# A change to a kernel

A Trainium2 kernel in raw Bass. Each change is traced through the code before it is run; then its result is given, and at the end why.

## The inputs

From the reference program:

~~~python
D_MODEL = 1024
BATCH = 1
SEQ = 512
DEPTH = 1
DEC_BATCH = 1
DEC_SEQ = 64
PAST_LEN = 256
CHUNK = 64
QBLOCK = 128
HEAD_DIM = 64
A_HEADS = 8
A_KV_HEADS = 2
IDX_HEADS = 8
IDX_DIM = 64
B_HEADS = 4
TOPK_MAX = 256
D_FF = -(-8 * D_MODEL // (3 * 256)) * 256
ROPE_THETA = 10000.0
EPS = 1e-6
A_WIDTH = A_HEADS * HEAD_DIM
A_KV_WIDTH = A_KV_HEADS * HEAD_DIM
IDX_Q_WIDTH = IDX_HEADS * IDX_DIM
B_QK_WIDTH = B_HEADS * 2 * HEAD_DIM
B_V_WIDTH = B_HEADS * 2 * HEAD_DIM
IN_SPLITS = (A_WIDTH, A_KV_WIDTH, A_KV_WIDTH, IDX_Q_WIDTH, IDX_DIM, IDX_HEADS,
             B_QK_WIDTH, B_QK_WIDTH, B_V_WIDTH, D_MODEL, D_MODEL)
IN_COLS = sum(IN_SPLITS)
SPLIT_POINTS = tuple(sum(IN_SPLITS[:i + 1]) for i in range(len(IN_SPLITS) - 1))
IDX_SCALE = (IDX_HEADS * IDX_DIM) ** -0.5
ATTN_SCALE = HEAD_DIM ** -0.5
kernel_name = 'hybrid_dsa_diff_stream_encoder_step'
_drawn_inputs = setup_inputs
def setup_inputs(seed: int = 0) -> dict:
    key = jax.random.key(seed)
    ks = jax.random.split(key, 32)
    D = D_MODEL
    def nrm(k, shape, scale):
        return jax.random.normal(k, shape, jnp.float32) * scale
    return {
        'x_prompt': nrm(ks[0], (BATCH, SEQ, D), 1.0),
        'x_sample': nrm(ks[1], (DEC_BATCH, DEC_SEQ, D), 1.0),
        'cache_a_k': nrm(ks[2], (DEPTH, DEC_BATCH, PAST_LEN, A_KV_HEADS, HEAD_DIM), 1.0),
        'cache_a_v': nrm(ks[3], (DEPTH, DEC_BATCH, PAST_LEN, A_KV_HEADS, HEAD_DIM), 1.0),
        'cache_idx_k': nrm(ks[4], (DEPTH, DEC_BATCH, PAST_LEN, IDX_DIM), 1.0),
        'cache_b_k': nrm(ks[5], (DEPTH, DEC_BATCH, PAST_LEN, B_HEADS, 2, HEAD_DIM), 1.0),
        'cache_b_v': nrm(ks[6], (DEPTH, DEC_BATCH, PAST_LEN, B_HEADS, 2 * HEAD_DIM), 1.0),
        'c_prompt': nrm(ks[7], (BATCH, D), 1.0),
        'c_sample': nrm(ks[8], (DEC_BATCH, D), 1.0),
        'w_ada': nrm(ks[9], (DEPTH, D, 6 * D), 0.5 * D ** -0.5),
        'b_ada': nrm(ks[10], (DEPTH, 6 * D), 0.02),
        'g_pre_mix': 1.0 + nrm(ks[11], (DEPTH, D), 0.05),
        'g_post_mix': 1.0 + nrm(ks[12], (DEPTH, D), 0.05),
        'g_pre_ffn': 1.0 + nrm(ks[13], (DEPTH, D), 0.05),
        'g_post_ffn': 1.0 + nrm(ks[14], (DEPTH, D), 0.05),
        'w_in': nrm(ks[15], (DEPTH, D, IN_COLS), D ** -0.5),
        'lam_q1': nrm(ks[16], (DEPTH, HEAD_DIM), 0.1),
        'lam_k1': nrm(ks[17], (DEPTH, HEAD_DIM), 0.1),
        'lam_q2': nrm(ks[18], (DEPTH, HEAD_DIM), 0.1),
        'lam_k2': nrm(ks[19], (DEPTH, HEAD_DIM), 0.1),
        'w_o_a': nrm(ks[20], (DEPTH, A_WIDTH, D), A_WIDTH ** -0.5),
        'w_o_b': nrm(ks[21], (DEPTH, B_V_WIDTH, D), B_V_WIDTH ** -0.5),
        'w_out': nrm(ks[22], (DEPTH, D, D), D ** -0.5),
        'w_gate': nrm(ks[23], (DEPTH, D, D_FF), D ** -0.5),
        'w_up': nrm(ks[24], (DEPTH, D, D_FF), D ** -0.5),
        'w_down': nrm(ks[25], (DEPTH, D_FF, D), D_FF ** -0.5),
    }
def setup_inputs(seed=0):
    import zlib
    import numpy as np
    out = dict(_drawn_inputs(seed))
    spreads = {}
    factors = {'g_post_mix': 3.707, 'g_pre_ffn': 2.902, 'g_post_ffn': 3.882}
    for name, (base, spread) in spreads.items():
        noise = np.random.default_rng([zlib.crc32(name.encode()), seed]).standard_normal(out[name].shape)
        drawn = base * np.exp(spread * noise) if base else spread * noise
        out[name] = __import__('jax').numpy.asarray(drawn.astype(out[name].dtype))
    for name, factor in factors.items():
        out[name] = (out[name] * factor).astype(out[name].dtype)
    return out
~~~

## The kernel

This version passes the check below. Parts that the changes do not touch are left out, as marked.

~~~python
import math
from contextlib import ExitStack
import numpy as np
import concourse.bass as bass
from concourse import mybir
F32 = mybir.dt.float32
F32R = mybir.dt.float32r
ALU = mybir.AluOpType
ACT = mybir.ActivationFunctionType
AX = mybir.AxisListType
P = 128
D = 1024
KC = D // P
NS, NP_ = 64, 512
T = NS + NP_
HALF = T // 2
PAST = 256
KEYS = PAST + T
# ... lines 19 to 21 left out
AW, AKV, IQ, IH = 512, 128, 512, 8
BW = 512
TOPK_P, TOPK_S = min(256, NP_ // 4), min(256, (PAST + NS) // 4)
VW = AKV + BW
VWI = VW + IH
# ... lines 27 to 33 left out
NEG = -1e30
# ... lines 35 to 37 left out
NKEY = [PAST + NS, P, 2 * P, 3 * P, 4 * P]
NMOV = [max(n, 256) for n in NKEY]
NBLK = [-(-n // P) for n in NKEY]
# ... lines 41 to 43 left out
MBOFF = [sum(NKEY[:i]) for i in range(5)]
NG = 8
NU = NG * 5
# ... lines 47 to 52 stand in the diff
            3: [("ka", 0), ("qa", 0)], 4: [("qa", 1)], 5: [("qa", 2)], 6: [("qa", 3)], 7: [("ga", 0)]}[g]
RES_POOL = (2, 5)
RES_DVE = (0, 1, 3, 4, 6, 7)
# ... lines 56 to 64 stand in the diff
    ch += [("gb", 0)]
    for d in range(KC):
        for name in ("ga", "gb"):
            ch += [(name, d + 1)] if d + 1 < KC else []
        ch += [("wo", d)]
    return ch
CH = plan()
C_OUT = len(CH)
# ... lines 73 to 106 stand in the diff
        nonlocal s, rounds
        s += [("topk",) + r for r in rounds[:k]]
# ... lines 109 to 114 left out
    last = project(("kb", 0), [])
    last = project(("qb", 0), last)
    topk(3)
    last = project(("kb", 1), last)
# ... lines 119 to 134 left out
    waiting = last
    for u in range(NU + 3):
# ... lines 137 to 150 left out
        waiting = []
        for part, half in ((fill[u][:cut], 0), (fill[u][cut:], 1)):
# ... lines 153 to 166 left out
def build(nc, a, o):
    with ExitStack() as ctx:
        base = -(-nc.sbuf_base // 64) * 64
        at = {"x": base}
        def sb(name, shape, dt=F32, where=None):
            n = int(np.prod(shape[1:])) * 4
            off = where
            if where is None:
                off = at["x"]
                at["x"] += -(-n // 32) * 32
            assert off + n <= nc.sbuf_usable_end, name
            return nc.alloc_sbuf_tensor_at(name, shape, dt, offset=off), off + n
        cos, _ = sb("cos", [P, T])
        sin, _ = sb("sin", [P, T])
        off_cos, off_sin = base, base + T * 4
        off_cs = at["x"]
        cstat, _ = sb("cstat", [P, KC * 4 + P - 4], F32R)
        cs4 = cstat[:, 0:KC * 4].rearrange("p (k f) -> p k f", f=4)
        row, _ = sb("row", [P, 512])
        ident, _ = sb("ident", [P, P])
        ones, _ = sb("ones", [P, P])
        ada, _ = sb("ada", [P, 48, 2])
        bada, _ = sb("bada", [P, 48, 2])
        gains, _ = sb("gains", [P, 4, KC])
        gs, _ = sb("gs", [P, 2, KC, 2])
        gg, _ = sb("gg", [P, 2, KC, 2])
        ct, _ = sb("ct", [P, KC, 2])
        cf, _ = sb("cf", [P, KC, 2])
        hmask, _ = sb("hmask", [P, 2])
        wis, _ = sb("wis", [P, 5, IH])
        lam, _ = sb("lam", [P, 3])
        eps, _ = sb("eps", [P, 1])
        mx, _ = sb("mx", [P, NU, 2])
        nmx, _ = sb("nmx", [P, NU, 2])
        esum, _ = sb("esum", [P, NU, 2])
        rsum, _ = sb("rsum", [P, NU, 2])
        nlr, _ = sb("nlr", [P, 20])
        osq, _ = sb("osq", [P, 20])
        orms, _ = sb("orms", [P, 20])
        top8, _ = sb("top8", [P, 8])
        scratch, _ = sb("scratch", [P, 1])
        t4, _ = sb("t4", [P, 4, 4])
        raw_off = at["x"]
        raw, _ = sb("raw", [P, RAW, 1024])
        rawd, _ = sb("rawd", [P, 2, BLK_DOWN * P], where=raw_off)
        off_whi = at["x"]
        whi, _ = sb("whi", [P, RING, 1024], F32R)
        off_wlo = at["x"]
        wlo, _ = sb("wlo", [P, RING, 1024], F32R)
# ... lines 216 to 221 left out
        hl, _ = sb("hl", [P, KC, T], F32R)
        ymix, _ = sb("ymix", [P, KC, T], where=h_off)
        xres, _ = sb("xres", [P, KC, T], where=h_off + KC * T * 4)
# ... lines 225 to 229 left out
        oT, _ = sb("oT", [P, KC, T], F32, A0)
        ki, e = sb("ki", [P, 2, 2, KEYS], F32R, n)
        ob, _ = sb("ob", [P, 20, P], F32, n)
# ... lines 233 to 238 left out
        wv_h, n = sb("wv_h", [P, KC, VWI], F32R, e)
        wv_l, n = sb("wv_l", [P, KC, VWI], F32R, n)
        n = max(n, pe_)
        v_off = n
        vt, n = sb("vt", [P, 7, VWI], F32, n)
# ... lines 244 to 249 stand in the diff
        ro, n = sb("ro", [P, 2, KEYS], F32, n)
        on, n = sb("on", [P, P], F32, n)
        assert n <= nc.sbuf_usable_end, n
        raw0, n = sb("raw0", [P, RAW0, 1024], F32, A0)
        assert n <= e
        sq0, n = sb("sq0", [P, KC, T], F32, e)
        assert n <= v_off
        xt, n = sb("xt", [P, KC, T], F32, v_off)
# ... lines 258 to 276 left out
        x1, _ = sb("x1", [P, KC, T], F32, A0)
# ... lines 278 to 283 left out
        acc1, _ = sb("acc1", [P, T], F32, off_cs)
        acc2, _ = sb("acc2", [P, T], F32, off_cs)
# ... lines 286 to 288 left out
        ft, _ = sb("ft", [P, T], F32, off_cos)
        sg, _ = sb("sg", [P, T], F32, off_sin)
        rms3, _ = sb("rms3", [P, T], F32, off_cos)
        sq2, _ = sb("sq2", [P, KC, T], F32, h_off + KC * T * 4)
        rstd3, _ = sb("rstd3", [P, T], F32, off_sin)
# ... lines 294 to 301 left out
        def sem(name):
            return ctx.enter_context(nc.semaphore(name))
# ... lines 304 to 306 left out
        raw_in = [sem(f"raw_in{i}") for i in range(RAW)]
# ... lines 308 to 313 left out
        vp_out, vs_out = sem("vp_out"), sem("vs_out")
        y_out = sem("y_out")
# ... lines 316 to 322 stand in the diff
        pj_act = sem("pj_act")
        pj_dve = sem("pj_dve")
# ... lines 325 to 329 left out
        mod_ready, zs_ready, zc_ready, rope_o, rope_hi, rope_lo = sem("mod_ready"), sem("zs_ready"), sem("zc_ready"), sem("rope_o"), sem("rope_hi"), sem("rope_lo")
# ... lines 331 to 346 left out
        def tile(who, *names):
            for name in names:
                tile_of[name] = len(takers)
            takers.append(who)
# ... lines 351 to 379 left out
        def pj_free(pe, n):
            if n >= 2:
                who = takers[n - 2]
                pe.wait_ge(pj_act if who == "A" else pj_dve, taken(n - 2, who))
        SPANS = ((1, 0, NS), (0, NS, T))
        def two(ap):
            return ap.rearrange("p (a b) -> p a b", a=2)
# ... lines 387 to 398 stand in the diff
            if c < N_ADA0:
                eng.wait_ge(raw0_in[c % RAW0], 16 * (c // RAW0 + 1))
            else:
                eng.wait_ge(raw_in[raw_slot(c)], 16 * ((c - N_ADA0) // RAW + 1))
        def raw_of(c):
            return raw0[:, c % RAW0, :] if c < N_ADA0 else raw[:, raw_slot(c), :]
        def wait_used(eng, c, turns=None, chunks=0):
            if c >= C_DN:
                d, k = divmod(c - C_DN, 2)
                if k == 0:
                    eng.wait_ge(down_used, d + 1)
                    return
                tile = T_DN + d
            elif c >= C_GU:
                tile = T_GU + c - C_GU
            elif c >= C_OUT:
                tile = T_OUT + c - C_OUT
            elif CH[c][0] == "ada":
                eng.wait_ge(ada_used, c + 1)
                return
            elif CH[c][0] == "wo":
                tile = tile_of[("ob", CH[c][1])]
            else:
# ... lines 422 to 434 stand in the diff
        def q_of(c):
            name, j = c
            if name == "qi":
# ... lines 438 to 440 left out
        def rope_dst_free(eng, c):
            name, j = c
            if name == "kb":
                if j < 2:
                    eng.wait_ge(pj_full, full(tile_of[("v", 1)]))
                else:
                    eng.wait_ge(qk_ready, 5 * (j - 1))
            elif name == "qb":
                if j >= 2:
                    eng.wait_ge(qk_ready, 5 * (j - 1))
            elif name == "ka":
                eng.wait_ge(qk_ready, 15)
            elif name == "qa":
                eng.wait_ge(qk_ready, 5 * (3 + j))
# ... lines 455 to 461 left out
        def _(sp):
            def load(c):
                if c < N_ADA0:
                    if c >= RAW0:
                        sp.wait_ge(w_lo_dve, c - RAW0 + 1)
                    sp.dma_start(raw_of(c), a["w_ada"][c]).then_inc(raw0_in[c % RAW0], 16)
                    return
                if c >= N_ADA0 + RAW:
                    wait_lo(sp, c - RAW)
# ... lines 471 to 482 stand in the diff
            def load_keys(k):
                r = ROPE_AT[k]
                if r >= 2:
                    sp.wait_ge(rope_hi, r - 1)
                    sp.wait_ge(rope_lo, r - 1)
                    if ROPES[r - 2] in KT_AT:
                        sp.wait_ge(k_out[KT_AT[ROPES[r - 2]]], 16)
                sp.dma_start(ro[:, r % 2, 0:PAST], a["cache_k"][KT_AT[k]]).then_inc(cache_in[KT_AT[k]], 16)
            sp.dma_start(ct[:, :, :], a["cT"]).then_inc(c_in, 16)
            for h in range(2):
                sp.dma_start(xt[:, 4 * h:4 * h + 4, :], a["xT"][:, 4 * h:4 * h + 4, :]).then_inc(x_in, 16)
            for c in range(N_ADA0 + 3):
                load(c)
                if c == 1:
                    for dst, src in ((ident, "ident"), (bada, "bada"), (gains, "gains"), (lamv, "lamv"),
                                     (hmask, "hmask")):
                        sp.dma_start(dst[...], a[src]).then_inc(misc_in, 16)
            sp.dma_start(cos[:, :], a["cos"]).then_inc(trig_in, 16)
# ... lines 501 to 510 stand in the diff
                        for out_sem in (vp_out, vs_out, *k_out):
                            sp.wait_ge(out_sem, 16)
                    if k >= RAW_A:
                        sp.wait_ge(a_lo, k - RAW_A + 1)
                    sp.dma_start(rawa[:, k % RAW_A, :], a["w_ada"][N_ADA0 + k]).then_inc(rawa_in[k % RAW_A], 16)
                if c - 2 > AT[KTILES[0]] and c - 2 < C_OUT and CH[c - 2] in KT_AT:
                    load_keys(CH[c - 2])
            wait_used(sp, AT[("gb", KC - 1)])
            sp.dma_start(xres[:, :, :], a["xT"]).then_inc(xres_in, 16)
            with sp.Fori(0, (C_DN - C_OUT - 4) // (2 * RAW)) as i:
                for k in range(2 * RAW):
                    c = C_OUT + 4 + k
                    sp.wait_ge(w_lo, i * (2 * RAW) + lo_count(c - RAW))
                    sp.dma_start(raw[:, raw_slot(c), :], a["w_s"][bass.ds(i * (2 * RAW) + (S_OUT + 4 + k), 1)]
                                 .rearrange("a p n -> p (a n)")).then_inc(raw_in[raw_slot(c)], 16)
            sp.wait_ge(w_lo, lo_count(C_DN - 1))
            for k in range(2):
                sp.dma_start(rawd[:, k, :], a["w_d"][k]).then_inc(down_in[k], 16)
            with sp.Fori(0, KC - 1) as i:
                for k in range(2):
                    sp.wait_ge(w_lo, i * 2 + (lo_count(C_DN + k)))
                    sp.dma_start(rawd[:, k, :], a["w_d"][bass.ds(i * 2 + (2 + k), 1)]
                                 .rearrange("a p n -> p (a n)")).then_inc(down_in[k], 16)
            for kc in RES_ORDER:
                wait_x1(sp, 1, kc)
                sp.dma_start(o["yT"][kc], x1[:, kc, :]).then_inc(y_out, 16)
            sp.wait_ge(y_out, 16 * KC)
            sp.wait_ge(vp_out, 16)
            sp.wait_ge(vs_out, 16)
            for s in k_out:
                sp.wait_ge(s, 16)
        @block.scalar
# ... lines 543 to 557 stand in the diff
            act.wait_ge(c_silu, 1)
            act.activation(cs4[:, :, 0:2], cf[:, :, :], ACT.Copy).then_inc(c_hi, 1)
# ... lines 560 to 562 left out
            for c in range(RING):
                hi(c)
            def rows(n):
# ... lines 566 to 568 left out
                act.activation(row[0:4, :], lg[0:4, n % 2, :], ACT.Copy).then_inc(ada_sb, 1)
            def rms(tile, dst, n):
                act.wait_ge(pj_full, full(tile))
                act.wait_ge(consts, 3)
# ... lines 573 to 592 stand in the diff
                n, r = tile_of[c], ROPE_AT[CH[c]]
                act.wait_ge(pj_full, full(n))
                if r == 0:
# ... lines 596 to 602 stand in the diff
                act.wait_ge(rope_o, r + 1)
                rope_dst_free(act, name)
                if name in KT_AT:
# ... lines 606 to 608 left out
                    dst = kz_of(name)
# ... lines 610 to 612 left out
                else:
                    act.activation(q_of(name)[0], ro[:, r % 2, PAST:KEYS], ACT.Copy).then_inc(rope_hi, 1)
            def gate(name, d):
# ... lines 616 to 619 left out
                act.activation(two(gates[d % 2][:, 0 if name == "ga" else 1, :]), pj_view(n), ACT.Sigmoid)\
                   .then_inc(pj_act, 1)
            ix = 0
            sets = 0
            for s in SCHED:
                if s[0] == "end":
                    c = s[1]
                    if CH[c] in ROPE_AT:
# ... lines 628 to 636 stand in the diff
                    blk = 2 if t == 0 else 2 + t
                    act.activation(two(vt[:, blk, :]), pj[tile_of[("v", t)] % 2][:, :, 0:VH], ACT.Copy)\
                       .then_inc(pj_act, 1)
                    act.wait_ge(pj_act, taken(tile_of[("v", t)], "A"))
                    if t == 0:
                        act.dma_start(o["v_s"], vt[0:NS, 2, 0:VW]).then_inc(vs_out, 16)
                elif s[0] == "idx":
# ... lines 644 to 650 left out
                elif s[0] == "exp":
# ... lines 652 to 656 left out
                    for m in range(2):
                        src = lg[:, m, 0:NKEY[t]] if diff else ee[:, u % 3, m, 0:NKEY[t]]
# ... lines 659 to 675 left out
            def hi_ada(k):
                if k >= N_ADA - N_ADA0:
                    return
                act.wait_ge(rawa_in[k % RAW_A], 16 * (k // RAW_A + 1))
                if k >= RING_A:
                    act.wait_ge(ada_used, N_ADA0 + k - RING_A + 1)
                act.activation(ahi[:, k % RING_A, :], rawa[:, k % RAW_A, :], ACT.Copy).then_inc(a_hi, 1)
            for kc in (0, 1, 2, 4, 5, 6, 7, 3):
                if kc == 3:
# ... lines 685 to 691 stand in the diff
            for d in range(KC):
# ... lines 693 to 702 stand in the diff
                else:
                    hi_ada(4 * d + RING_A)
# ... lines 705 to 711 stand in the diff
                act.activation(two(ymix[:, d, :]), pj_view(n), ACT.Copy).then_inc(pj_act, 1)
            act.activation(scratch[:, 0:1], eps[:, 0:1], ACT.Sqrt)
# ... lines 714 to 724 stand in the diff
            act.wait_ge(rstd_ready, 2)
            rms(tile_of["stat2"], rms1, 2)
            for kc in range(KC):
                act.wait_ge(hf_ready, KC + kc + 1)
                act.activation(hh2[:, kc, :], hf1[:, kc, :], ACT.Copy).then_inc(h_hi, 1)
            def hi_down(d, k):
                act.wait_ge(down_in[k], 16 * (d + 1))
                wait_used(act, C_DN + 2 * d + k - 2)
                act.activation(dhi[k][:, :], rawd[:, k, :], ACT.Copy).then_inc(w_hi, 1)
            def gu(i, t0, n_tiles):
                for t in range(t0, t0 + n_tiles):
# ... lines 736 to 739 left out
                    act.activation(two(sg[:, :]), pj_view(n), ACT.Silu).then_inc(pj_act, 1)
                    if t == FC - 1:
                        hi_down(0, 0)
                    for k in range(2):
                        c = C_GU + 2 * t + k + RING
                        if c < C_DN:
                            act.wait_ge(raw_in[raw_slot(c)], i * 32 + 16 * ((c - N_ADA0) // RAW + 1))
# ... lines 747 to 749 left out
                    act.activation(fh[:, bass.ds(i * 3 + t, 1), :].rearrange("p a n -> p (a n)"),
                                   ft[:, :], ACT.Copy).then_inc(f_hi, 1)
# ... lines 752 to 764 left out
        def _(pool):
            pool.memset(cstat[:, :].bitcast(F32), 0.0).then_inc(consts, 1)
            pool.memset(ones[:, :], 1.0).then_inc(consts, 1)
            pool.memset(eps[:, :], EPS).then_inc(consts, 1)
            def lo(c):
# ... lines 770 to 781 stand in the diff
                pool.wait_ge(sq_ready, kc + 1)
                pool.wait_ge(acc_ready, kc - 1)
                pool.tensor_tensor(acc0[:, :], acc0[:, :], sq0[:, kc, :], ALU.add).then_inc(acc_ready, 1)
# ... lines 785 to 791 stand in the diff
                    ins = pool.tensor_scalar(hf[:, c0:c1], xr[:, c0:c1], gs[:, n, kc, w:w + 1], ada[:, sh + kc, w:w + 1],
                                             ALU.mult, ALU.add)
                ins.then_inc(hf_ready, 1)
            for kc in range(KC):
                pool.wait_ge(xr_pool, kc + 1)
# ... lines 797 to 818 stand in the diff
                            pool.wait_ge(rope_lo, r - 1)
                            if ROPES[r - 2] in KT_AT:
                                pool.wait_ge(k_out[KT_AT[ROPES[r - 2]]], 16)
                        pool.tensor_tensor(ro[:, r % 2, PAST:KEYS], zc[:, :], zs[:, :], ALU.add).then_inc(rope_o, 1)
                elif s[0] == "v" and s[1] == 1:
                    pool.wait_ge(pj_act, taken(tile_of[("v", 1)], "A"))
# ... lines 825 to 835 stand in the diff
            pool.wait_ge(gg_ready, 4)
            def y_tile(n, d, acc, sq):
# ... lines 838 to 842 left out
                pool.wait_ge(pj_act, taken((T_OUT, T_DN)[n] + d, "A"))
                for w, c0, c1 in SPANS:
                    ins = pool.tensor_scalar(ymix[:, d, c0:c1], ymix[:, d, c0:c1], gg[:, n, d, w:w + 1], 1.0, ALU.mult,
                                             ALU.mult)
                ins.then_inc(y_scaled, 1)
            def residual(n, rstd, x):
                pool.wait_ge(y_scaled, (n + 1) * KC)
                for i, kc in enumerate(RES_POOL):
                    pool.tensor_tensor(ymix[:, kc, :], ymix[:, kc, :], rstd[:, :], ALU.mult).then_inc(yr_ready, 1)
                    pool.wait_ge(yr_ready, n * len(RES_POOL) + i + 1)
# ... lines 853 to 861 stand in the diff
            pool.wait_ge(mod_ready, 4)
            pool.wait_ge(rstd_ready, 3)
            for kc in range(KC):
# ... lines 865 to 869 left out
                if kc in (0, 3):
                    own = RES_POOL[kc // 3]
                    pool.tensor_tensor(xr1[:, own, :], x1[:, own, :], rstd2[:, :], ALU.mult).then_inc(xr_pool, 1)
            def gu_lo(i, t0, n_tiles):
                for t in range(t0, t0 + n_tiles):
                    for k in range(2):
                        c = C_GU + 2 * t + k + RING
                        if c < C_DN:
                            pool.wait_ge(raw_in[raw_slot(c)], i * 32 + 16 * ((c - N_ADA0) // RAW + 1))
                            pool.wait_ge(w_hi, i * 6 + (c + 1))
                            wait_used(pool, c - RING, i, 6)
                            pool.tensor_tensor(wlo[:, slot(c), :], raw[:, raw_slot(c), :],
                                               whi[:, slot(c), :].bitcast(F32), ALU.subtract).then_inc(w_lo, 1)
# ... lines 883 to 905 left out
        def _(v):
            chain = [0]
            def link(ins):
                chain[0] += 1
                ins.then_inc(dve, 1)
                v.wait_ge(dve, chain[0])
# ... lines 912 to 914 left out
            def ada_columns(n):
                v.wait_ge(ada_cols, n + 1)
                link(v.tensor_copy(t4[:, :, :], tb[:, 0:16].rearrange("p (a b) -> p a b", a=4)))
                dst = ada[:, 4 * n:4 * n + 4, :]
                link(v.tensor_tensor(dst, t4[:, :, 0:2], t4[:, :, 2:4], ALU.add))
                v.tensor_tensor(dst, dst, bada[:, 4 * n:4 * n + 4, :], ALU.add).then_inc(ada_done, 1)
            def lo(c):
                wait_raw(v, c)
                v.wait_ge(w_hi, c + 1)
                v.tensor_tensor(wlo[:, slot(c), :], raw_of(c), whi[:, slot(c), :].bitcast(F32), ALU.subtract)\
                 .then_inc(w_lo_dve, 1)
# ... lines 926 to 930 left out
            for c in range(N_ADA0):
# ... lines 932 to 935 left out
                if c == C_STAT0 - 1:
                    v.wait_ge(pj_act, taken(tile_of["stat0"], "A"))
# ... lines 938 to 940 left out
            def gain_scale(n, sc):
                for w in range(2):
                    v.scalar_tensor_tensor(out=gs[:, n, :, w], in0=ada[:, sc:sc + KC, w], scalar=1.0,
                                           in1=gains[:, 2 * n, :], op0=ALU.add, op1=ALU.mult).then_inc(mod_ready, 1)
            gain_scale(0, KC)
            def modulated_lo(n, hf, hi_, lo_, kc):
                v.wait_ge(h_hi, n * KC + kc + 1)
                v.tensor_tensor(lo_[:, kc, :], hf, hi_[:, kc, :].bitcast(F32), ALU.subtract).then_inc(h_lo, 1)
# ... lines 949 to 965 stand in the diff
                    v.wait_ge(a_hi, k + 1)
                    v.tensor_tensor(alo[:, k % RING_A, :], rawa[:, k % RAW_A, :], ahi[:, k % RING_A, :].bitcast(F32),
                                    ALU.subtract).then_inc(a_lo, 1)
# ... lines 969 to 985 stand in the diff
                v.wait_ge(rope_hi, r + 1)
                if name in KT_AT:
                    dst = kz_of(name)
                    for m in range(2):
                        ins = v.scalar_tensor_tensor(out=dst[:, 1, m, :], in0=ro[:, r % 2, :], scalar=hmask[:, m:m + 1],
                                                     in1=dst[:, 0, m, :].bitcast(F32), op0=ALU.mult, op1=ALU.subtract)
                    ins.then_inc(rope_lo, 1)
                else:
                    qh, ql = q_of(name)
                    v.tensor_tensor(ql, ro[:, r % 2, PAST:KEYS], qh.bitcast(F32), ALU.subtract).then_inc(rope_lo, 1)
# ... lines 996 to 999 left out
                v.tensor_copy(oT[:, j, 0:NS], pj[tile % 2][:, 1, 0:NS]).then_inc(pj_dve, 1)
# ... lines 1001 to 1009 stand in the diff
                    take_out(s[2])
                elif s[0] == "v":
                    t = s[1]
                    v.wait_ge(pj_act, taken(tile_of[("v", t)], "A"))
                    link(v.tensor_scalar(wis[:, t, :], vt[:, 2 if t == 0 else 2 + t, VW:VWI], IDX_SCALE, None, ALU.mult))
                elif s[0] == "idx":
# ... lines 1016 to 1019 left out
                    if h == 0:
                        v.tensor_scalar(m, r, wis[:, t, 0:1], None, ALU.mult).then_inc(ix_acc, 1)
# ... lines 1022 to 1056 left out
                elif s[0] == "comb":
# ... lines 1058 to 1063 left out
                    if diff:
                        link(v.scalar_tensor_tensor(out=nlr[:, u:u + 1], in0=esum[:, u, 0:1], scalar=lam[:, 2:3],
                                                    in1=rsum[:, u, 1:2], op0=ALU.mult, op1=ALU.mult))
                        ins = v.scalar_tensor_tensor(out=e0, in0=e1_, scalar=nlr[:, u:u + 1], in1=e0, op0=ALU.mult,
# ... lines 1068 to 1110 left out
            for d in range(KC):
# ... lines 1112 to 1117 left out
                v.wait_ge(pj_act, taken(tile_of[AT[("gb", d)]], "A"))
                ga, gb = gates[d % 2][:, 0, :], gates[d % 2][:, 1, :]
# ... lines 1120 to 1182 left out
        def _(pe):
# ... lines 1184 to 1240 left out
            def outputs(src, dst):
# ... lines 1242 to 1245 left out
                else:
                    pe.wait_ge(o_ready, 20 + 5 * (src + 1))
# ... lines 1248 to 1254 left out
            for s in SCHED:
                if s[0] == "part":
# ... lines 1257 to 1260 left out
                    for kc in range(k0, k1):
                        if c == N_ADA0:
                            pe.wait_ge(h_lo, kc + 1)
                        ins = blocks(c, tile_of[c], [kc], hh, hl, 0, KC - 1)
                        if kc == KC - 1:
                            ins.then_inc(pj_full, 1)
# ... lines 1267 to 1273 stand in the diff
                    pj_free(pe, tile)
                    q = slice(QCOL[t], QCOL[t] + P)
                    for kc in range(KC):
                        for x, w in ((hh, wv_h), (hh, wv_l), (hl, wv_h)):
                            for h in range(2):
                                ins = mm(pj[tile % 2][:, h, 0:VH], x[:, kc, q], w[:, kc, h * VH:(h + 1) * VH],
                                         start=(kc == 0 and w is wv_h and x is hh), stop=(kc == KC - 1 and x is hl))
                    ins.then_inc(pj_full, 1)
                elif s[0] == "idx":
                    t, h = s[1], s[2]
                    if ix == 0:
                        pe.wait_ge(rope_lo, N_KI)
# ... lines 1286 to 1288 left out
                    logits(pe, lg[:, ix % 2, 0:NMOV[t]], qi_h[:, j, :], qi_l[:, j, :], ki, m, t).then_inc(ix_full, 1)
# ... lines 1290 to 1429 left out
def kernel(**inputs):
# ... lines 1431 to 1457 left out
    cos, sin = _np.cos(ang).astype(_np.float32), _np.sin(ang).astype(_np.float32)
# ... lines 1459 to 1463 left out
        both = _np.concatenate([a_, b_], axis=1).T
        caches.append(both[pair(0, HD)])
    cv = _np.concatenate([x["cache_a_v"][0, 0].reshape(PAST, AKV), x["cache_b_v"][0, 0].reshape(PAST, BW)], axis=1)
    arrays = {
        "w_s": _np.stack(ws), "w_v": w_in[:, v_cols].reshape(KC, P, VWI), "w_ada": w_ada, "w_d": w_d,
        "xT": tokens.T.reshape(KC, P, T).transpose(1, 0, 2),
        "cT": _np.stack([columns(x["c_prompt"][0]), columns(x["c_sample"][0])], axis=2),
        "bada": _np.stack([columns(x["b_ada"][0])] * 2, axis=2),
# ... lines 1472 to 1478 stand in the diff
    arrays = {k: _np.ascontiguousarray(v) for k, v in arrays.items()}
    nc = _bacc.Bacc("TRN2", target_bir_lowering=False, num_devices=1)
# ... lines 1481 to 1498 left out
    return tuple(_np.ascontiguousarray(t) for t in res)
~~~

## The check

Each version is built for the chip and then run in the instruction-level simulator with its race detector on. The run must end, and the outputs must be finite and agree with the reference within bounds. A version can fail by a data race, a semaphore race, a deadlock, NaN or inf, wrong values, a read of memory that it has not written, or a refusal by the build. The simulator fills memory that was never written with NaN and refuses most reads of bytes that still belong to an earlier tile. The race detector takes semaphore waits and drains, with what follows from them, as order. Queue order serves between TensorE's matmuls and transposes, except in the row-tile case below; on another engine it does not order a compute instruction's write after an earlier compute instruction's read, whatever the distance. It also counts as data races, when nothing orders them, two engines on one PSUM bank and 32-partition quadrant, reads included; two matmuls from different row tiles of one tiling mode into one bank and quadrant; and two Pool instructions in which different Q7 cores both read or both write the same 16 partitions, the cores being counted from each operand's start partition. A wait on an engine's compute instruction covers its earlier compute instructions. Most reads of SBUF or PSUM bytes last written under another tensor's name are refused, padding included.

## Change 1, to the kernel above

~~~diff
--- before.py
+++ after.py
@@ -47,6 +47,7 @@
 RING, RAW, RAW0 = 3, 3, 7
 C_STAT0 = 5
 RING_A, RAW_A = 3, 2
+RAW_V = 7
 N_ADA, N_ADA0 = 48, 16
 def group_chunks(g):
     return {0: [("qb", 1)], 1: [("kb", 2), ("qb", 2)], 2: [("kb", 3), ("qb", 3)],
@@ -56,9 +57,7 @@
 RES_ORDER = (0, 1, 3, 2, 4, 6, 5, 7)
 def plan():
     ch = [("ada", n, q) for n in range(4) for q in range(4)]
-    ch += [("ki", 0)]
-    for j in range(4):
-        ch += [("v", 2 * j), ("v", 2 * j + 1), ("qi", j)]
+    ch += [("ki", 0)] + [("qi", j) for j in range(4)]
     ch += [("kb", 0), ("qb", 0), ("kb", 1)]
     for g in range(NG):
         ch += group_chunks(g)
@@ -73,34 +72,24 @@
 C_GU = C_OUT + KC
 C_DN = C_GU + 2 * FC
 AT = {c: i for i, c in enumerate(CH)}
-IN_RING = [i for i, c in enumerate(CH) if c[0] != "v"]
-RING_AT = {c: i for i, c in enumerate(IN_RING)}
 ROPES = [c for c in CH if c[0] in ("ki", "qi", "kb", "qb", "ka", "qa")]
 ROPE_AT = {c: i for i, c in enumerate(ROPES)}
 KTILES = [c for c in ROPES if c[0][0] == "k"]
 KT_AT = {c: i for i, c in enumerate(KTILES)}
 N_KI = ROPE_AT[("qi", 3)] + 1
-def ring(c):
-    return RING_AT[c] if c < C_OUT else c - KC
-def ring_before(c):
-    r = ring(c) - RING
-    return IN_RING[r] if r < len(IN_RING) else r + KC
 def slot(c):
-    return (ring(c) - ring(C_DN - 1)) % RING
+    return (c - C_DN + 1) % RING
 def raw_slot(c):
     return (c - N_ADA0) % RAW
-def split_after(c):
-    r = ring(c)
-    last = [IN_RING[i] if i < len(IN_RING) else i + KC for i in (r + RING - 1, r + RING)]
-    return range(last[0] + 1, last[1] + 1)
 def schedule():
     s = []
-    def project(c, waiting):
-        s.extend([("part", AT[c], 0, KC)] + [("split", w) for w in waiting] + [("end", AT[c])])
+    def project(c, waiting, values=()):
+        s.extend([("part", AT[c], 0, KC)] + [("split", w) for w in waiting] + [("end", AT[c])]
+                 + [("vsplit", k) for k in values])
         return [AT[c]]
     last = []
-    for c in ROPES[:N_KI]:
-        last = project(c, last)
+    for c, values in zip(ROPES[:N_KI], ((), (0, 1, 2), (3, 4, 5), (6, 7), ())):
+        last = project(c, last, values)
     s += [("split", c) for c in last] + [("vload",)]
     rounds = [(t, r) for t in (4, 3, 2, 0) for r in range(ROUNDS[t])]
     def topk(k):
@@ -244,6 +233,8 @@
         mb, n = sb("mb", [P, MBOFF[4] + NKEY[4]], F32, n)
         e_off = n
         ee, n = sb("ee", [P, 3, 2, 512], F32, n)
+        assert v_off + 7 * VWI * 4 + RAW_V * VWI * 4 <= n
+        rawv, _ = sb("rawv", [P, RAW_V, VWI], F32, v_off + 7 * VWI * 4)
         z, n = sb("z", [P, T], F32, n)
         zc, n = sb("zc", [P, T], F32, n)
         zs, n = sb("zs", [P, T], F32, n)
@@ -316,7 +307,8 @@
         w_hi = sem("w_hi")
         w_lo = sem("w_lo")
         w_lo_dve = sem("w_lo_dve")
-        wv_lo = sem("wv_lo")
+        wv_hi, wv_lo = sem("wv_hi"), sem("wv_lo")
+        rawv_in = [sem(f"rawv_in{i}") for i in range(RAW_V)]
         ada_used = sem("ada_used")
         down_used = sem("down_used")
         pj_full = sem("pj_full")
@@ -387,12 +379,10 @@
         def pj_view(n):
             return pj[n % 2][:, :, 0:HALF]
         def lo_count(c):
-            return sum(x[0] not in ("ada", "v") for x in CH[:c + 1]) + max(c + 1 - C_OUT, 0)
+            return c + 1 - N_ADA0
         def wait_lo(eng, c):
             if c < N_ADA0:
                 eng.wait_ge(w_lo_dve, c + 1)
-            elif c < C_OUT and CH[c][0] == "v":
-                eng.wait_ge(wv_lo, CH[c][1] + 1)
             else:
                 eng.wait_ge(w_lo, lo_count(c))
         def wait_raw(eng, c):
@@ -422,13 +412,15 @@
                 tile = tile_of[c]
             eng.wait_ge(pj_full, full(tile) if turns is None else turns * chunks + full(tile))
         def slot_free(eng, c):
-            if ring(c) >= RING:
-                wait_used(eng, ring_before(c))
+            if c >= RING:
+                wait_used(eng, c - RING)
         def wait_x1(eng, n, kc):
             if kc in RES_POOL:
                 eng.wait_ge(x1_pool, n * len(RES_POOL) + RES_POOL.index(kc) + 1)
             else:
                 eng.wait_ge(x1_dve, n * len(RES_DVE) + RES_DVE.index(kc) + 1)
+        def half_turn(eng):
+            eng.tensor_tensor(zs[:, :], zs[:, :], sin[:, :], ALU.mult).then_inc(zs_ready, 1)
         def kz_of(c):
             name, j = c
             return ki if name == "ki" else (kz1 if name == "kb" and j % 2 else kz0)
@@ -471,12 +463,13 @@
                 name = CH[c] if c < C_OUT else None
                 if name is None:
                     src = a["w_s"][S_OUT + c - C_OUT]
-                elif name[0] == "v":
-                    src = a["w_v"][name[1]]
                 else:
                     src = a["w_s"][W_ROW[name]]
-                dst = raw[:, raw_slot(c), 0:VWI if name and name[0] == "v" else 1024]
-                sp.dma_start(dst, src).then_inc(raw_in[raw_slot(c)], 16)
+                sp.dma_start(raw[:, raw_slot(c), :], src).then_inc(raw_in[raw_slot(c)], 16)
+            def load_v(k):
+                if k >= RAW_V:
+                    sp.wait_ge(wv_lo, k - RAW_V + 1)
+                sp.dma_start(rawv[:, k % RAW_V, :], a["w_v"][k]).then_inc(rawv_in[k % RAW_V], 16)
             def ada_loads_after(c):
                 first = AT[("ga", 1)] + 2
                 return [k for k in range(N_ADA - N_ADA0) if min(first + 3 * k // 4, C_OUT + 3) == c]
@@ -501,10 +494,15 @@
             sp.dma_start(sin[:, :], a["sin"]).then_inc(trig_in, 16)
             for c in range(N_ADA0 + 3, C_OUT + 4):
                 load(c)
-                if c == AT[("v", 3)]:
+                if c == AT[("qi", 3)] - 1:
                     sp.wait_ge(h_lo, KC)
                     load_keys(KTILES[0])
+                    for k in range(RAW_V):
+                        load_v(k)
                     sp.dma_start(vt[:, 0:2, 0:VW], a["cache_v"]).then_inc(vcache_in, 16)
+                if c == AT[("qi", 3)] + 1:
+                    for k in range(RAW_V, KC):
+                        load_v(k)
                 for k in ada_loads_after(c):
                     if k == 0:
                         sp.wait_ge(pt_used, sets_before(NU))
@@ -543,15 +541,11 @@
         def _(act):
             def hi(c):
                 wait_raw(act, c)
-                if c < C_OUT and CH[c][0] == "v":
-                    dst, src = wv_h[:, CH[c][1], :], raw[:, raw_slot(c), 0:VWI]
-                else:
-                    slot_free(act, c)
-                    dst, src = whi[:, slot(c), :], raw_of(c)
-                act.activation(dst, src, ACT.Copy).then_inc(w_hi, 1)
-            def hi_after(c):
-                for x in split_after(c):
-                    hi(x)
+                slot_free(act, c)
+                act.activation(whi[:, slot(c), :], raw_of(c), ACT.Copy).then_inc(w_hi, 1)
+            def hi_v(k):
+                act.wait_ge(rawv_in[k % RAW_V], 16 * (k // RAW_V + 1))
+                act.activation(wv_h[:, k, :], rawv[:, k % RAW_V, :], ACT.Copy).then_inc(wv_hi, 1)
             act.wait_ge(c_in, 16)
             act.activation(cf[:, :, :], ct[:, :, :], ACT.Silu).then_inc(c_silu, 1)
             act.wait_ge(consts, 3)
@@ -573,20 +567,17 @@
                 act.activation(two(dst[:, :]), pj_view(tile), ACT.Sqrt, bias=eps[:, 0:1], scale=1.0 / D)\
                    .then_inc(pj_act, 1)
             for c in range(N_ADA0 - 2):
-                hi_after(c)
+                hi(c + RING)
                 if c % 4 == 3:
                     rows(c // 4)
                 if c == C_STAT0 - 1:
                     rms(tile_of["stat0"], rms0, 0)
             rows(N_ADA0 // 4 - 1)
-            ahead = [*split_after(N_ADA0 - 2), *split_after(N_ADA0 - 1)]
             for kc in range(KC):
                 act.wait_ge(hf_ready, kc + 1)
                 act.activation(hh[:, kc, :], hf0[:, kc % 3, :], ACT.Copy).then_inc(h_hi, 1)
-                if kc in (2, 4):
-                    hi(ahead.pop(0))
-            for c in ahead:
-                hi(c)
+                if kc in (1, 3):
+                    hi(N_ADA0 + 1 + kc // 2)
             act.wait_ge(lam_dots, 1)
             act.activation(lam[:, 0:2], lam[:, 0:2], ACT.Exp).then_inc(lam_exp, 1)
             def rope_evac(c):
@@ -596,7 +587,9 @@
                     act.wait_ge(h_lo, KC)
                 if r >= 1:
                     act.wait_ge(rope_o, r)
-                act.activation(two(z[:, :]), pj_view(n), ACT.Copy).then_inc(pj_act, 1)
+                act.activation(two(z[:, :]), pj_view(n), ACT.Copy)
+                act.activation(two(zs[64:128, :]), pj_view(n)[0:64], ACT.Copy)
+                act.activation(two(zs[0:64, :]), pj_view(n)[64:128], ACT.Copy).then_inc(pj_act, 1)
             def rope_split(c):
                 name = CH[c]
                 r = ROPE_AT[name]
@@ -628,9 +621,11 @@
                         rope_evac(c)
                     else:
                         gate(*CH[c])
-                    hi_after(c)
+                    hi(c + RING)
                 elif s[0] == "split":
                     rope_split(s[1])
+                elif s[0] == "vsplit":
+                    hi_v(s[1])
                 elif s[0] == "v":
                     t = s[1]
                     act.wait_ge(pj_full, full(tile_of[("v", t)]))
@@ -685,7 +680,7 @@
                     hi_ada(0)
                     hi_ada(1)
                     gate("ga", 1)
-                    hi_after(AT[("ga", 1)])
+                    hi(AT[("ga", 1)] + RING)
                     hi_ada(2)
                     act.wait_ge(pj_dve, taken(tile_of[("otr", 3)], "D"))
                 act.activation(oth[:, kc, :], oT[:, kc, :], ACT.Copy).then_inc(ot_hi, 1)
@@ -693,10 +688,10 @@
                 if d + 1 < KC:
                     if d:
                         gate("ga", d + 1)
-                        hi_after(AT[("ga", d + 1)])
+                        hi(AT[("ga", d + 1)] + RING)
                     hi_ada(4 * d + RING_A)
                     gate("gb", d + 1)
-                    hi_after(AT[("gb", d + 1)])
+                    hi(AT[("gb", d + 1)] + RING)
                     hi_ada(4 * d + RING_A + 1)
                     hi_ada(4 * d + RING_A + 2)
                     hi_ada(4 * d + RING_A + 3)
@@ -705,7 +700,7 @@
                 rows(4 + d)
                 act.wait_ge(m_ready, d + 1)
                 act.activation(mh[:, d, :], mt[:, :], ACT.Copy).then_inc(m_hi, 1)
-                hi_after(AT[("wo", d)])
+                hi(AT[("wo", d)] + RING)
             def y_tile(n, d, sq):
                 act.wait_ge(pj_full, full(n))
                 act.activation(two(sq[:, d, :]), pj_view(n), ACT.Square).then_inc(ysq_ready, 1)
@@ -714,11 +709,11 @@
             for d in range(KC):
                 if d < KC - 1:
                     y_tile(T_OUT + d, d, sq1)
-                    hi_after(C_OUT + d)
+                    hi(C_OUT + d + RING)
                 else:
                     y_tile(T_OUT + d, d, sq1)
             rms(tile_of["stat1"], rms1, 1)
-            hi_after(C_OUT + KC - 1)
+            hi(C_OUT + KC - 1 + RING)
             for kc in RES_ORDER:
                 wait_x1(act, 0, kc)
                 act.activation(sq1[:, kc, :], x1[:, kc, :], ACT.Square).then_inc(sq_ready, 1)
@@ -770,12 +765,8 @@
                 wait_raw(pool, c)
                 pool.wait_ge(w_hi, c + 1)
                 slot_free(pool, c)
-                dst, h, src = wlo[:, slot(c), :], whi[:, slot(c), :], raw_of(c)
-                pool.tensor_tensor(dst, src, h.bitcast(F32), ALU.subtract).then_inc(w_lo, 1)
-            def lo_after(c):
-                for x in split_after(c):
-                    if x >= C_OUT or CH[x][0] not in ("v", "ada"):
-                        lo(x)
+                pool.tensor_tensor(wlo[:, slot(c), :], raw_of(c), whi[:, slot(c), :].bitcast(F32), ALU.subtract)\
+                    .then_inc(w_lo, 1)
             pool.wait_ge(sq_ready, 2)
             pool.tensor_tensor(acc0[:, :], sq0[:, 0, :], sq0[:, 1, :], ALU.add).then_inc(acc_ready, 1)
             for kc in range(2, KC):
@@ -785,7 +776,7 @@
             pool.wait_ge(rstd_ready, 1)
             for kc in range(KC):
                 pool.tensor_tensor(xt[:, kc, :], xt[:, kc, :], rstd0[:, :], ALU.mult).then_inc(xr_pool, 1)
-            lo_after(N_ADA0 - 3)
+            lo(N_ADA0)
             pool.wait_ge(mod_ready, 2)
             def modulate(n, sh, xr, hf, kc):
                 for w, c0, c1 in SPANS:
@@ -797,22 +788,24 @@
                 if kc >= 3:
                     pool.wait_ge(h_lo, kc - 2)
                 modulate(0, 0, xt[:, kc, :], hf0[:, kc % 3, :], kc)
-            for c in (N_ADA0 - 2, N_ADA0 - 1):
-                lo_after(c)
+            lo(N_ADA0 + 1)
+            lo(N_ADA0 + 2)
             pool.wait_ge(trig_in, 32)
             for s in SCHED:
                 if s[0] == "end":
                     c = s[1]
                     if CH[c] not in ROPE_AT:
-                        lo_after(c)
+                        lo(c + RING)
                     else:
                         r = ROPE_AT[CH[c]]
                         pool.wait_ge(pj_act, taken(tile_of[c], "A"))
                         if r >= 1:
                             pool.wait_ge(rope_o, r)
                         pool.tensor_tensor(zc[:, :], z[:, :], cos[:, :], ALU.mult).then_inc(zc_ready, 1)
-                        lo_after(c)
-                        pool.wait_ge(zs_ready, 2 * (r + 1))
+                        if r >= N_KI:
+                            half_turn(pool)
+                        lo(c + RING)
+                        pool.wait_ge(zs_ready, r + 1)
                         pool.wait_ge(zc_ready, r + 1)
                         if r >= 2:
                             pool.wait_ge(rope_hi, r - 1)
@@ -825,11 +818,11 @@
                     pool.dma_start(o["v_p"], vt[:, 3:7, 0:VW]).then_inc(vp_out, 16)
             for d in range(KC):
                 if d + 1 < KC:
-                    lo_after(AT[("ga", d + 1)])
-                    lo_after(AT[("gb", d + 1)])
+                    lo(AT[("ga", d + 1)] + RING)
+                    lo(AT[("gb", d + 1)] + RING)
                 pool.wait_ge(m_hi, d + 1)
                 pool.tensor_tensor(ml[:, d, :], mt[:, :], mh[:, d, :].bitcast(F32), ALU.subtract).then_inc(m_lo, 1)
-                lo_after(AT[("wo", d)])
+                lo(AT[("wo", d)] + RING)
             pool.wait_ge(ada_done, 12)
             pool.memset(acc1[:, :], 0.0).then_inc(acc_zero, 1)
             pool.wait_ge(acc_zero, 1)
@@ -853,9 +846,9 @@
                     pool.tensor_tensor(x1[:, kc, :], ymix[:, kc, :], x[:, kc, :], ALU.add).then_inc(x1_pool, 1)
             for d in range(KC):
                 if d < KC - 1:
-                    lo_after(C_OUT + d)
+                    lo(C_OUT + d + RING)
                 y_tile(0, d, acc1, sq1)
-            lo_after(C_OUT + KC - 1)
+            lo(C_OUT + KC - 1 + RING)
             pool.wait_ge(xres_in, 16)
             pool.wait_ge(rstd_ready, 2)
             residual(0, rstd1, xres)
@@ -949,17 +942,10 @@
             for kc in range(KC):
                 modulated_lo(0, hf0[:, kc % 3, :], hh, hl, kc)
             def v_lo(k):
-                c = AT[("v", k)]
-                wait_raw(v, c)
-                v.wait_ge(w_hi, c + 1)
-                v.tensor_tensor(wv_l[:, k, :], raw[:, raw_slot(c), 0:VWI], wv_h[:, k, :].bitcast(F32), ALU.subtract)\
+                v.wait_ge(rawv_in[k % RAW_V], 16 * (k // RAW_V + 1))
+                v.wait_ge(wv_hi, k + 1)
+                v.tensor_tensor(wv_l[:, k, :], rawv[:, k % RAW_V, :], wv_h[:, k, :].bitcast(F32), ALU.subtract)\
                  .then_inc(wv_lo, 1)
-            def v_lo_after(c):
-                for x in split_after(c):
-                    if x < C_OUT and CH[x][0] == "v":
-                        v_lo(CH[x][1])
-            v_lo_after(N_ADA0 - 2)
-            v_lo_after(N_ADA0 - 1)
             def lo_ada(k):
                 if k < N_ADA - N_ADA0:
                     v.wait_ge(rawa_in[k % RAW_A], 16 * (k // RAW_A + 1))
@@ -969,17 +955,11 @@
             v.wait_ge(lam_exp, 1)
             link(v.tensor_tensor(lam[:, 2:3], lam[:, 0:1], lam[:, 1:2], ALU.subtract))
             link(v.tensor_scalar(lam[:, 2:3], lam[:, 2:3], -1.0, -LAM_INIT, ALU.mult, ALU.add))
-            t1 = mb[:, MBOFF[1]:MBOFF[1] + NKEY[1]]
-            link(v.memset(t1, 0.0))
-            link(v.memset(mb[0:64, MBOFF[1] + 64:MBOFF[1] + P], NEG))
             v.wait_ge(trig_in, 32)
             def rope(c):
                 r = ROPE_AT[CH[c]]
                 v.wait_ge(pj_act, taken(tile_of[c], "A"))
-                if r:
-                    v.wait_ge(rope_o, r)
-                v.tensor_tensor(zs[64:128, :], z[0:64, :], sin[0:64, :], ALU.mult).then_inc(zs_ready, 1)
-                v.tensor_tensor(zs[0:64, :], z[64:128, :], sin[64:128, :], ALU.mult).then_inc(zs_ready, 1)
+                half_turn(v)
             def rope_lo_part(c):
                 name = CH[c]
                 r = ROPE_AT[name]
@@ -1001,9 +981,13 @@
             ix = 0
             for s in SCHED:
                 if s[0] == "end":
-                    if CH[s[1]] in ROPE_AT:
+                    if ROPE_AT.get(CH[s[1]], N_KI) < N_KI:
                         rope(s[1])
-                    v_lo_after(s[1])
+                elif s[0] == "vsplit":
+                    v_lo(s[1])
+                elif s[0] == "vload":
+                    link(v.memset(mb[:, MBOFF[1]:MBOFF[1] + NKEY[1]], 0.0))
+                    link(v.memset(mb[0:64, MBOFF[1] + 64:MBOFF[1] + P], NEG))
                 elif s[0] == "split":
                     rope_lo_part(s[1])
                 elif s[0] == "otr":
@@ -1267,7 +1251,7 @@
                 elif s[0] == "otr":
                     outputs(s[1], s[2])
                 elif s[0] == "vload":
-                    wait_lo(pe, AT[("v", KC - 1)])
+                    pe.wait_ge(wv_lo, KC)
                 elif s[0] == "v":
                     t = s[1]
                     tile = tile_of[("v", t)]
@@ -1472,7 +1456,7 @@
         "gains": _np.stack([columns(x[n][0]) for n in ("g_pre_mix", "g_post_mix", "g_pre_ffn", "g_post_ffn")], axis=1),
         "lamv": _np.broadcast_to(_np.stack([x[n][0] for n in ("lam_q1", "lam_q2", "lam_k1", "lam_k2")])[None], (P, 4, HD)),
         "hmask": _np.stack([own == 0, own == 1], axis=1).astype(_np.float32),
-        "cos": _np.tile(cos, (4, 1)), "sin": _np.concatenate([sin, sin, -sin, -sin], axis=0),
+        "cos": _np.tile(cos, (4, 1)), "sin": _np.concatenate([-sin, -sin, sin, sin], axis=0),
         "ident": _np.eye(P, dtype=_np.float32),
         "cache_k": _np.stack(caches), "cache_v": cv.reshape(2, P, VW).transpose(1, 0, 2),
     }
~~~

### Trace

1. The hunks in order.
 - Constants: `RAW_V = 7`. `plan()` drops the eight "v" chunks, leaving ki0=16, qi0..3=17..20, kb0=21.
 - `ring`, `ring_before`, `split_after` go; `slot(c)` becomes `(c - C_DN + 1) % RING`. `schedule` gains "vsplit" items.
 - SBUF: new `rawv` [P,7,648] placed over `mb`/`ee`. Semaphores: `wv_hi`, `rawv_in[0..6]`.
 - `lo_count`, `wait_lo`, `slot_free` simplified; `half_turn` added.
 - SP: `load_v`, at c = 19 and c = 21.
 - ACT: `hi_v`, `hi(c + RING)`, and `rope_evac` now also writes `zs` swapped.
 - Pool: `lo(c + RING)`, plus `half_turn` for r >= 5.
 - DVE: `v_lo` from `rawv`, the `mb` memsets moved to "vload", `half_turn` for r < 5.
 - PE: `wait_ge(wv_lo, KC)`. Host: the sign order of `sin`.

2. Chunk numbering on ACT. The first loop gives hi 0,1,2, then `hi(c + RING)` for c=0..13 gives 3..16, then kc=1 gives `hi(17)` and kc=3 gives `hi(18)`. End 16 gives 19, end 17 gives 20, and so on. `w_hi` is therefore c+1 after hi(c), which is what `pool.wait_ge(w_hi, c + 1)` expects. Every later call is AT+RING for its own c, so the sequence stays whole where printed: ga1, gb1, wo0, and on to `hi(C_OUT + KC - 1 + RING)`.

3. `w_lo` counts. Pool issues lo(16), lo(17), lo(18), then 19 onward. `lo_count(c) = c + 1 - N_ADA0` gives 1, 2, 3, 4. In SP, load(19) waits `w_lo` 1 and load(22) waits 4. In the Fori, FC = 22, so C_DN-C_OUT = 52 and (52-4)/6 = 8 trips, with six increments each, as `i * (2 * RAW) + lo_count(c - RAW)` says. Slots repeat mod 3 in a six-chunk trip. These counts agree.

4. Placement of `rawv`. VWI = 648, so 7*648*4 = 18144 bytes, beginning 18144 past `v_off`. `mb` is MBOFF[4]+NKEY[4] = 1088+512 = 1600 floats = 6400 bytes; `ee` is 12288; together 18688 >= 18144, so the assert holds. Nothing grows. `xt` is 8*576*4 = 18432 bytes from `v_off`, so its last 288 bytes lie under rawv[0]. Can the DMA land on live `xt` data? SP does `sp.wait_ge(h_lo, KC)` first; h_lo 8 follows h_hi 8, which follows hf_ready 8, issued by Pool's last read of `xt[:, 7, :]`. That closes `xt`. The other prelude tensors (lines 258 to 276, left out) cannot be placed. `hf0` is read by the same instructions that raise h_lo. The lambda dots must stand before the modulated loop on DVE, or in unprinted lines; the printed code puts only `lam_exp` work after it, and that uses `lam`.

5. `load_v` and a possible deadlock. At c=19 slots 0..6 are filled. At c=21 `load_v(7)` waits `wv_lo` 1. Does v_lo(0) depend on anything behind it in SP? v_lo(0) comes after end qi0 (c=17). ACT at that end runs hi(20), whose load precedes c=21; load(20) waits w_lo 2 and load(21) waits w_lo 3, both from lo(17), lo(18) before Pool's SCHED. Then `hi_v(0)` needs `rawv_in[0]` 16. So wv_lo 1 arrives. hi(22), at end 19, needs load(22), which follows load_v(7) and waits w_lo 4 = lo(19), at end 16 on Pool. No cycle.

6. Reuse of rawv[0]. `wv_lo` 1 is raised by v_lo(0), which waited `wv_hi` 1, so both readers of k=0 are done before the second DMA. `rawv_in[0]` goes 16 then 32 with one DMA in flight at a time; k=7 waits 16*(7//7+1) = 32. No semaphore race.

7. The handover from `rawv` to `mb`. The memset of mb[:,320:448] covers bytes 1280..1792 of rawv[0]. DVE's own v_lo(7) reads these bytes earlier, and queue order does not cover a write after a read there. What wait lies between? After vsplit 7 DVE runs the split of qi2, then `half_turn` of qi3 (zs_ready 5), then the split of qi3 with `v.wait_ge(rope_hi, 5)`. rope_hi 5 follows ACT's `act.wait_ge(rope_o, r + 1)`, and Pool's rope_o 5 waits `zs_ready` 5, a DVE increment issued after v_lo(7). The wait returns to DVE and covers v_lo(7). ACT's reads are covered by `v.wait_ge(wv_hi, 8)`. The second memset is linked after the first. This closes.

8. The handover to `ee`. PE passes `pe.wait_ge(wv_lo, KC)` before "v" and "idx"; ACT's idx output follows PE's `ix_full`. So all `rawv` reads precede any write that ACT makes after that point. Readers of the t=1 part of `mb` are left out; they come in units after vload, and the memset stands earlier on DVE than before any mask work. Any wait on a later DVE instruction covers it.

9. ACT's new writes to `zs`. `two(zs[64:128, :])` from `pj_view(n)[0:64]` is [64,2,288] on both sides; starts are 0 and 64, 64 partitions. The SBUF write and PSUM read are legal for ScalarE. The two copies cover all 128 partitions, so `zs` is fully written under its own name. Only the third increments `pj_act`, keeping the one count per tile, and a wait on it covers the first two. WAR: `act.wait_ge(rope_o, r)` covers Pool's add r-1, the last reader of `z`, `zc` and `zs`; for r=0 it is h_lo 8.

10. `half_turn`. In place on `zs` with `sin`, both inputs starting at quadrant 0. DVE (r=0..4) waits `pj_act` and trig_in 32. Removing DVE's `rope_o` wait: ACT held it before writing, so the order arrives through pj_act. Pool (r>=5) waited `pj_act` and `rope_o`, both covering `zs`. The counter: DVE gives 1..5, Pool gives 6 only after its own wait for 5 at r=4. `pool.wait_ge(zs_ready, r + 1)` then orders Pool's own add after it, including r=5 at 6. No two sources can meet one value.

11. Values. Before: zs[64:128] = z[0:64]*(+sin), zs[0:64] = z[64:128]*(-sin). Now the swapped copy is multiplied by [-sin,-sin,sin,sin] at the destination rows: rows 0..63 take -sin, rows 64..127 take +sin. Same result, and the printed code has no other reader of `sin`. `w_v` rows are split by kc, v_lo subtracts the same `wv_h`, and PE uses both after eight.

12. Rope on DVE for r >= 5 is gone together with its waits. `rope_lo_part` still has `v.wait_ge(rope_hi, r + 1)`, which follows rope_o, so `ro` is ordered. The "vsplit" items on PE and Pool meet no printed branch and fall through there, as "split" does on Pool. Whether a left-out line still names `ring`, `t1` or `v_lo_after` cannot be told from print.

13. Weighing. No fault follows from the printed lines. The riskiest access is the `mb` memset over bytes that DVE itself reads as rawv[0] for k=7; `v.wait_ge(rope_hi, r + 1)` for qi3, through zs_ready 5, closes it. Next is the DMA onto the tail of `xt` and its neighbours, closed for `xt` by `sp.wait_ge(h_lo, KC)`. The remaining doubt is the unprinted overlays and readers. The forecast is that the version passes.

Verdict before the run: it passes the check (chance of passing: 85 in 100).

### Result

The version passed the check.

## Why change 1 passed

A near version failed with a data race:

~~~text
RaceCondition: Serialization hazard (Pool instruction with Q7 core 4 writing SBUF partitions 64-79 then Pool instruction with Q7 core 0 writing SBUF partitions 64-79): the earlier instruction is Pool instruction #59 and engine Pool is only synchronized with Pool instructions through #57 when the current instruction issues; two Q7 cores both reading, or both writing, the same 16 SBUF partitions at the same time can corrupt data and hang the Pool engine (seen on trn2 hardware). Make the Pool engine wait for the earlier instruction's completion before it issues the current one.
Earlier instruction:
[cut]
~~~

From that version to this one:

~~~diff
--- before.py
+++ after.py
@@ -421,6 +421,5 @@
                 eng.wait_ge(x1_dve, n * len(RES_DVE) + RES_DVE.index(kc) + 1)
         def half_turn(eng):
-            eng.tensor_tensor(zs[64:128, :], z[0:64, :], sin[0:64, :], ALU.mult).then_inc(zs_ready, 1)
-            eng.tensor_tensor(zs[0:64, :], z[64:128, :], sin[64:128, :], ALU.mult).then_inc(zs_ready, 1)
+            eng.tensor_tensor(zs[:, :], zs[:, :], sin[:, :], ALU.mult).then_inc(zs_ready, 1)
         def kz_of(c):
             name, j = c
@@ -589,5 +588,7 @@
                 if r >= 1:
                     act.wait_ge(rope_o, r)
-                act.activation(two(z[:, :]), pj_view(n), ACT.Copy).then_inc(pj_act, 1)
+                act.activation(two(z[:, :]), pj_view(n), ACT.Copy)
+                act.activation(two(zs[64:128, :]), pj_view(n)[0:64], ACT.Copy)
+                act.activation(two(zs[0:64, :]), pj_view(n)[64:128], ACT.Copy).then_inc(pj_act, 1)
             def rope_split(c):
                 name = CH[c]
@@ -805,5 +806,5 @@
                             half_turn(pool)
                         lo(c + RING)
-                        pool.wait_ge(zs_ready, 2 * (r + 1))
+                        pool.wait_ge(zs_ready, r + 1)
                         pool.wait_ge(zc_ready, r + 1)
                         if r >= 2:
@@ -959,6 +960,4 @@
                 r = ROPE_AT[CH[c]]
                 v.wait_ge(pj_act, taken(tile_of[c], "A"))
-                if r:
-                    v.wait_ge(rope_o, r)
                 half_turn(v)
             def rope_lo_part(c):
@@ -1458,5 +1457,5 @@
         "lamv": _np.broadcast_to(_np.stack([x[n][0] for n in ("lam_q1", "lam_q2", "lam_k1", "lam_k2")])[None], (P, 4, HD)),
         "hmask": _np.stack([own == 0, own == 1], axis=1).astype(_np.float32),
-        "cos": _np.tile(cos, (4, 1)), "sin": _np.concatenate([sin, sin, -sin, -sin], axis=0),
+        "cos": _np.tile(cos, (4, 1)), "sin": _np.concatenate([-sin, -sin, sin, sin], axis=0),
         "ident": _np.eye(P, dtype=_np.float32),
         "cache_k": _np.stack(caches), "cache_v": cv.reshape(2, P, VW).transpose(1, 0, 2),
~~~

The riskiest point is the rope half turn moving to Pool for r >= 5. Pool runs `half_turn(pool)` directly after the `zc` product, with no wait between them. What keeps this sound is `eng.tensor_tensor(zs[:, :], zs[:, :], sin[:, :], ALU.mult)`: every operand starts at partition 0 and spans 128, as the `zc` product and `lo` do, so a given Q7 core keeps the same 16 partitions throughout. ACT performs the half swap instead, by its copies into `zs[64:128, :]` and `zs[0:64, :]`, and `sin` carries the signs by destination row.

The near version wrote `zs[64:128, :]` on Pool. Counted from that operand's start, core 0 writes partitions 64-79. A full-width instruction writes them with core 4, which is the pair of cores in the message. The earlier instruction, #59, is likely the `zc` product; the message printed does not name its operands. Pool was synchronized only through #57.

The deciding rule comes from the message and the check: two cores both writing the same 16 partitions need a wait between them. The Trainium skill's GPSIMD page agrees that consecutive Pool instructions are no barrier between cores. In the kernel before the change the half-width products ran on DVE, which has no Q7 cores.

On a chip. No chip run of this version is shown, and a pass in the simulator leaves that open.

The trace in hindsight. The forecast was right. Steps 7, 9 and 10 decided it: the `rawv` to `mb` handover through `zs_ready` 5 and `rope_hi` 5, the ACT writes of `zs`, and the `zs_ready` count. One detail of step 9 is false: Pool's add reads `zc` and `zs` but not `z`, whose last reader is the `zc` product; a wait on the add also covers that earlier Pool instruction, so the conclusion stands. The counts recompute: 18144 against 18688 bytes, 288 bytes of `xt`, eight trips of six.

One omission: step 10 notes the start only as "both inputs starting at quadrant 0" and never asks which Q7 core serves which partitions when Pool takes over the half turn, the hazard the near version met. Step 4 leaves the other prelude overlays to left-out lines, and step 12 leaves possible leftover names there; the clean run settles both for the simulator.

To carry over. When an elementwise instruction moves from DVE to Pool, compare the start partition of each operand with those of the neighbouring Pool instructions: a start at 64 beside full-width work puts another Q7 core on the same 16 partitions, and where both read or both write them, it needs a wait, an explicit drain or a start at 0.
